# A change to a kernel

A Trainium2 kernel in Tile for eight cores. Each change is traced through the code before it is run; then its result is given, and at the end why.

## The inputs

From the reference program:

~~~python
D_MODEL = 1024
BATCH = 1
SEQ = 256
DEPTH = 2
N_META = 16
HEAD_DIM = 64
N_Q_HEADS = 8
N_KV_HEADS = 2
GROUP = N_Q_HEADS // N_KV_HEADS
ATTN_WIDTH = N_Q_HEADS * HEAD_DIM
KV_WIDTH = N_KV_HEADS * HEAD_DIM
WINDOW = 128
BLOCK = 128
CONV_CH = D_MODEL // 2
CONV_WIDTH = 31
N_BUCKETS = 32
MAX_DISTANCE = 128
D_FF = 2816
N_EXPERTS = 8
TOP_K = 2
D_EXPERT = 1408
N_DENSE = (DEPTH + 1) // 2
N_MOE = DEPTH // 2
ALPHA = (2 * DEPTH) ** 0.25
BETA = (8 * DEPTH) ** -0.25
LN_EPS = 1e-5
Q_END = ATTN_WIDTH
K_END = Q_END + KV_WIDTH
V_END = K_END + KV_WIDTH
GLU_END = V_END + 2 * CONV_CH
GA_END = GLU_END + D_MODEL
GC_END = GA_END + D_MODEL
IN_WIDTH = GC_END
kernel_name = "hybrid_swa_conformer_moe_deepnorm"
_drawn_inputs = setup_float32
def setup_float32(seed: int = 0) -> dict:
    key = jax.random.key(0)
    ks = iter(jax.random.split(key, 32))
    n = lambda shape, s: jax.random.normal(next(ks), shape, jnp.float32) * s
    D = D_MODEL
    return {
        "x": n((BATCH, SEQ, D), 1.0),
        "meta_tokens": n((N_META, D), 1.0),
        "emb_ln_g": 1.0 + n((D,), 0.02),
        "emb_ln_b": n((D,), 0.02),
        "rel_bias": n((N_BUCKETS, N_Q_HEADS), 0.5),
        "w_in": n((DEPTH, D, IN_WIDTH), D ** -0.5),
        "conv_dw": n((DEPTH, CONV_WIDTH, CONV_CH), CONV_WIDTH ** -0.5),
        "conv_b": n((DEPTH, CONV_CH), 0.02),
        "conv_ln_g": 1.0 + n((DEPTH, CONV_CH), 0.02),
        "conv_ln_b": n((DEPTH, CONV_CH), 0.02),
        "sinks": n((DEPTH, N_Q_HEADS), 0.5),
        "w_attn_proj": n((DEPTH, ATTN_WIDTH, D), ATTN_WIDTH ** -0.5),
        "w_conv_proj": n((DEPTH, CONV_CH, D), CONV_CH ** -0.5),
        "w_out": n((DEPTH, D, D), BETA * D ** -0.5),
        "ln1_g": 1.0 + n((DEPTH, D), 0.02),
        "ln1_b": n((DEPTH, D), 0.02),
        "ffn_w_gate": n((N_DENSE, D, D_FF), D ** -0.5),
        "ffn_w_up": n((N_DENSE, D, D_FF), D ** -0.5),
        "ffn_w_down": n((N_DENSE, D_FF, D), BETA * D_FF ** -0.5),
        "router": n((N_MOE, D, N_EXPERTS), D ** -0.5),
        "moe_w_gate": n((N_MOE, N_EXPERTS, D, D_EXPERT), D ** -0.5),
        "moe_w_up": n((N_MOE, N_EXPERTS, D, D_EXPERT), D ** -0.5),
        "moe_w_down": n((N_MOE, N_EXPERTS, D_EXPERT, D), BETA * D_EXPERT ** -0.5),
        "ln2_g": 1.0 + n((DEPTH, D), 0.02),
        "ln2_b": n((DEPTH, D), 0.02),
    }
def setup_float32(seed=0):
    import zlib
    import numpy as np
    out = dict(_drawn_inputs(seed))
    spreads = {}
    factors = {'conv_b': 4.655, 'conv_ln_g': 14.124, 'conv_ln_b': 14.635, 'sinks': 8.0, 'rel_bias': 2.727}
    for name, (base, spread) in spreads.items():
        noise = np.random.default_rng([zlib.crc32(name.encode()), seed]).standard_normal(out[name].shape)
        drawn = base * np.exp(spread * noise) if base else spread * noise
        out[name] = __import__('jax').numpy.asarray(drawn.astype(out[name].dtype))
    for name, factor in factors.items():
        out[name] = (out[name] * factor).astype(out[name].dtype)
    return out
def setup_inputs():
    return {k: jnp.asarray(v).astype(jnp.bfloat16) for k, v in setup_float32(0).items()}
~~~

## The kernel

This version passes the check below.

~~~python
import math
import ml_dtypes
import numpy as np
import concourse.bass as bass
from concourse import mybir
BF = mybir.dt.bfloat16
F32 = mybir.dt.float32
I32 = mybir.dt.int32
AF = mybir.ActivationFunctionType
OP = mybir.AluOpType
AX = mybir.AxisListType
G8 = [list(range(8))]
ALPHA = float((2 * 2) ** 0.25)
EPS = 1e-5
MASK = -30000.0
ORDER = ""
ALL = ("core_a", "core_b", "hbm")
def input_shard_spec():
    return {
        "rel_bias": (None, ALL),
        "conv_dw": (None, None, ALL),
        "conv_b": (None, ALL),
        "conv_ln_g": (None, ALL),
        "conv_ln_b": (None, ALL),
        "sinks": (None, ALL),
        "w_attn_proj": (None, None, ALL),
        "w_conv_proj": (None, None, ALL),
        "w_out": (None, ALL, None),
        "ffn_w_gate": (None, None, ALL),
        "ffn_w_up": (None, None, ALL),
        "ffn_w_down": (None, ALL, None),
        "moe_w_gate": (None, ALL, None, None),
        "moe_w_up": (None, ALL, None, None),
        "moe_w_down": (None, ALL, None, None),
    }
def _bucket(d):
    n = np.maximum(d, 0)
    nf = np.maximum(n, 1).astype(np.float32)
    large = 16 + (np.log(nf / np.float32(16)) / np.float32(np.log(128 / 16)) * 16).astype(np.int32)
    return np.where(n < 16, n, np.minimum(large, 31))
def _onehot():
    dists = [255 - np.arange(384), 271 - np.arange(272)]
    banded = [True, False]
    cols = []
    for d, banded_ in zip(dists, banded):
        m = np.zeros((33, len(d)), np.float32)
        b = _bucket(d)
        bad = ((d < 0) | (d >= 128)) if banded_ else np.zeros(len(d), bool)
        for i in range(len(d)):
            m[32 if bad[i] else b[i], i] = 1.0
        cols.append(m)
    return np.concatenate(cols, 1)
def kernel(tc, ins, outs):
    nc = tc.nc
    from contextlib import ExitStack
    with ExitStack() as es:
        cp = es.enter_context(tc.tile_pool(name="const", bufs=1))
        wp = es.enter_context(tc.tile_pool(name="wts", bufs=1))
        sp = es.enter_context(tc.tile_pool(name="work", bufs=1))
        gp = es.enter_context(tc.tile_pool(name="gath", bufs=1))
        pp = es.enter_context(tc.tile_pool(name="ps", bufs=4, space=bass.MemoryType.PSUM))
        dp = es.enter_context(tc.tile_pool(name="dram", bufs=1, space=bass.MemoryType.DRAM))
        _Kernel(nc, tc, ins, outs, cp, wp, sp, gp, pp, dp).run()
class _Kernel:
    def __init__(self, nc, tc, ins, outs, cp, wp, sp, gp, pp, dp):
        self.nc, self.tc, self.ins, self.outs = nc, tc, ins, outs
        self.cp, self.wp, self.sp, self.gp, self.pp, self.dp = cp, wp, sp, gp, pp, dp
        self.ncoll = 0
    def mm_ps(self, g):
        return self.pp.tile([128, 512], F32, tag=f"mm{g}", bufs=2, name="mm")
    def st_ps(self, g):
        return self.pp.tile([128, 512], F32, tag=f"st{g}", bufs=1, name="st")
    def tp_ps(self, g, n):
        return self.pp.tile([128, n], BF, tag=f"tp{g}", bufs=1, name="tp")
    def wk(self, g, shape, dt, name, tag=None):
        return self.sp.tile(shape, dt, name=name, tag=(tag or name) + str(g))
    def rsqrt(self, out, x, a, e, p=slice(0, 128)):
        self.rsqrt_seed(out, x, a, p)
        self.rsqrt_step(out, x, a, e)
    def rsqrt_seed(self, out, x, a, p=slice(0, 128)):
        nc = self.nc
        nc.scalar.activation(a, x.bitcast(I32), AF.Exp, scale=2 * self.seed_scale, bias=self.seedb[p, 0:1])
        nc.scalar.activation(out, x.bitcast(I32), AF.Exp, scale=self.seed_scale, bias=self.seedb[p, 1:2])
    def rsqrt_step(self, out, x, a, e):
        nc = self.nc
        nc.vector.tensor_tensor(e, a, x, OP.mult)
        nc.vector.scalar_tensor_tensor(a, e, -10.0 / 3.0, e, OP.add, OP.mult)
        nc.vector.scalar_tensor_tensor(out, a, 5.0, out, OP.add, OP.mult)
    def sig2(self, out, t, x):
        self.nc.vector.scalar_tensor_tensor(out, t, 1.0, x, OP.add, OP.mult)
    def coll(self, src, dst, inc_kw, feed=0):
        tc = self.tc
        self.ncoll += 1
        with tc.collective(
            replica_groups=G8, shared_outs=[dst], sems=1, stream=f"x{self.ncoll}"
        ) as cc:
            (r,) = cc.sems
            inc = cc.remote_dma_broadcast_einops(dst, src, remote_sem=r, **inc_kw)
            trig = cc.last_trigger
            cc.wait_inc(r, inc, acquire=[dst])
        while self.lazy and feed > 0:
            size, fn = self.lazy.pop(0)
            feed -= size
            d = fn()
            tc.add_manual_dep(
                d.ins, trig.ins.name,
                mybir.DependencyInfo(mybir.DependencyClass.Sync, mybir.DependencyReason.DATA),
                reason="weights behind the exchange",
            )
    def allgather(self, src, dims, dt, name, tag, feed):
        e = self.gp.tile([128, 8] + dims, dt, name=name, tag=tag)
        self.coll(src, e[:].rearrange("p r a b -> p r (a b)") if len(dims) == 2 else e[:],
                  dict(repeat="R p f -> S p R f"), feed)
        return e
    def interleave(self, gens):
        free = {}
        step = 0
        live = [[t, i, gen, None] for i, (t, gen) in enumerate(gens)]
        while live:
            ready = [e for e in live if e[1] == int(ORDER[step])] if step < len(ORDER) else [e for e in live if e[3] is None or e[3] in self.flags]
            e = min(ready, key=lambda e: (max(e[0], self.flags.get(e[3], 0.0)) + 1.5 * (e[1] == 1), e[1]))
            step += 1
            now = max(e[0], self.flags.get(e[3], 0.0))
            e[3] = None
            self.now = now
            try:
                spec = next(e[2])
            except StopIteration:
                live.remove(e)
                continue
            for eng, cost in spec:
                if eng == "W":
                    e[3] = cost
                elif eng == "F":
                    self.flags[cost] = now
                elif eng == "L":
                    now += cost
                else:
                    now = max(now, free.get(eng, 0.0)) + cost
                    free[eng] = now
                    now += 0.15
            e[0] = now
    def load_consts(self):
        nc, ins, cp, sp = self.nc, self.ins, self.cp, self.sp
        bf = ml_dtypes.bfloat16
        eye = np.eye(128, dtype=np.float32)
        i64 = np.concatenate([np.eye(64), np.eye(64)], 0).astype(np.float32)
        packed = np.concatenate([eye[::-1], i64], 1).astype(bf)
        idc = nc.inline_tensor(eye.astype(bf), name="id_const")
        pk = nc.inline_tensor(np.ascontiguousarray(packed), name="pk_const")
        oh = nc.inline_tensor(np.ascontiguousarray(_onehot().astype(bf)), name="oh_const")
        xa = sp.tile([128, 1024], BF, name="xa", tag="gt0")
        xm = sp.tile([16, 1024], BF, name="xm", tag="part0")
        xb = sp.tile([128, 1024], BF, name="xb", tag="gt1")
        self.xs = [xa, xm, xb]
        idt = cp.tile([128, 128], BF, name="idt")
        nc.scalar.preload_act_table_set("exp_and_others")
        rb = cp.tile([33, 1], BF, name="rb")
        nc.vector.memset(rb[:], MASK)
        ohs = sp.tile([33, 656], BF, name="ohs", tag="mact1")
        ve = cp.tile([16, 128], BF, name="ve")
        put = nc.sync.dma_start
        put(out=xa[:], in_=ins["x"][0, 0:128])
        put(out=xm[:], in_=ins["meta_tokens"][:, :])
        put(out=idt[:], in_=idc[:, :])
        put(out=rb[0:32, :], in_=ins["rel_bias"][:, :])
        put(out=ohs[:], in_=oh[:, :])
        put(out=ve[0:8, :], in_=ins["emb_ln_g"].rearrange("(k p) -> k p", p=128))
        put(out=ve[8:16, :], in_=ins["emb_ln_b"].rearrange("(k p) -> k p", p=128))
        put(out=xb[:], in_=ins["x"][0, 128:256])
        self.ident = idt[:]
        self.ve = ve
        small = nc.gpsimd.dma_start
        self.seed_scale = -0.5 * math.log(2.0) / 2**23
        self.seedb = cp.tile([128, 2], F32, name="seedb")
        nc.vector.memset(self.seedb[:, 0:1], math.log(2.0) * (127 - 0.043))
        nc.vector.memset(self.seedb[:, 1:2], 0.5 * math.log(2.0) * (127 - 0.043) + math.log(0.375))
        self.ones = cp.tile([128, 128], BF, name="ones")
        nc.vector.memset(self.ones[:], 1.0)
        self.avg = cp.tile([128, 128], BF, name="avg")
        nc.vector.memset(self.avg[:], 1.0 / 1024)
        self.cavg = cp.tile([128, 1], BF, name="cavg")
        nc.vector.memset(self.cavg[:], 1.0 / 512)
        self.pk = cp.tile([128, 192], BF, name="pk")
        small(out=self.pk[:], in_=pk[:, :])
        self.rev = self.pk[:, 0:128]
        self.i64 = self.pk[:, 128:192]
        dws = []
        for l in range(2):
            d = cp.tile([16, 128], BF, name=f"dwr{l}")
            nc.vector.memset(d[:], 0.0)
            dws.append(d)
        def dwload(l):
            small(out=dws[l][0:15, :], in_=ins["conv_dw"][l, 0:30].rearrange("(a b) c -> a (b c)", b=2))
            small(out=dws[l][15:16, 0:64], in_=ins["conv_dw"][l, 30:31])
        dwload(0)
        self.vt = cp.tile([96, 128], BF, name="vt")
        nc.vector.memset(self.vt[:], 0.0)
        self.snk = cp.tile([1, 2], BF, name="snk")
        def vecload():
            small(out=self.snk[:], in_=ins["sinks"].rearrange("a b -> b a"))
            row = 64
            for nm in ("conv_b", "conv_ln_g", "conv_ln_b"):
                small(out=self.vt[row:row + 2, 64:128], in_=ins[nm][:, :])
                row += 2
            row = 0
            for nm in ("ln1_g", "ln1_b", "ln2_g", "ln2_b"):
                small(out=self.vt[row:row + 16, :], in_=ins[nm].rearrange("l (k p) -> (l k) p", p=128))
                row += 16
            dwload(1)
        self.vecload = vecload
        self.consts2 = (dws, ohs, rb)
    def bias_vec(self):
        nc, cp = self.nc, self.cp
        dws, ohs, rb = self.consts2
        self.gvt = cp.tile([1, 656], BF, name="gv")
        self.gps = [self.st_ps(0), self.st_ps(1)]
        for (o, n), ps in zip(((0, 384), (384, 272)), self.gps):
            nc.tensor.matmul(ps[0:1, 0:n], lhsT=rb[:], rhs=ohs[:, o:o + n], start=True, stop=True)
    def bias_store(self):
        nc = self.nc
        self.hank = self.cp.tile([128, 400], BF, name="hank")
        for (o, n, w, d), ps in zip(((0, 384, 256, 0), (384, 272, 144, 256)), self.gps):
            nc.scalar.copy(self.gvt[:, o:o + n], ps[0:1, 0:n])
            base = self.gvt[0:1, o:o + n]
            src = bass.AP(tensor=base.tensor, offset=base.offset, ap=[base.ap[0], [1, 128], [1, w]])
            nc.scalar.dma_start(out=self.hank[:, d:d + w], in_=src)
    def bias_mats(self):
        nc, cp = self.nc, self.cp
        ps = self.st_ps(1)
        nc.tensor.matmul(ps[:, 0:400], lhsT=self.rev, rhs=self.hank[:], start=True, stop=True)
        self.bm = [cp.tile([128, 144], BF, name="bm0"), cp.tile([128, 272], BF, name="bm1")]
        nc.scalar.copy(self.bm[0][:, 0:16], ps[:, 384:400])
        nc.scalar.copy(self.bm[0][:, 16:144], ps[:, 128:256])
        nc.scalar.copy(self.bm[1][:, 0:16], ps[:, 256:272])
        nc.scalar.copy(self.bm[1][:, 16:272], ps[:, 0:256])
    def vec_consts(self):
        nc, cp = self.nc, self.cp
        ps = self.tp_ps(1, 96)
        nc.tensor.transpose(ps[:, 0:96], self.vt[:], self.ident[0:96, 0:96])
        self.vec = cp.tile([128, 96], F32, name="vec")
        nc.vector.tensor_copy(self.vec[:], ps[:, 0:96])
        self.cvh = cp.tile([128, 4], F32, name="cvh")
        nc.vector.tensor_scalar(self.cvh[:], self.vec[:, 66:70], 0.5, None, OP.mult)
        self.avec = cp.tile([128, 64], F32, name="avec")
        nc.vector.tensor_scalar(self.avec[:], self.vec[:, 0:64], ALPHA, None, OP.mult)
    def conv_consts(self, l):
        nc, cp = self.nc, self.cp
        dws, _, _ = self.consts2
        ps = self.tp_ps(1, 16)
        nc.tensor.transpose(ps[:, 0:16], dws[l][:], self.ident[0:16, 0:16])
        col = cp.tile([128, 16], F32, name=f"dwc{l}")
        nc.vector.tensor_scalar(col[:], ps[:, 0:16], 0.5, None, OP.mult)
        dg = cp.tile([128, 16, 64], BF, name=f"diag{l}")
        nc.gpsimd.tensor_tensor(
            dg[:],
            self.i64.unsqueeze(1).broadcast_to([128, 16, 64]),
            col[:].unsqueeze(2).broadcast_to([128, 16, 64]),
            OP.mult,
        )
        self.diag.append(dg)
    def load_weights(self):
        nc, tc, ins, wp = self.nc, self.tc, self.ins, self.wp
        pid = nc.sync.partition_id()
        kv = pid // 4
        self.win, self.wac, self.wo = [], [], []
        dma = nc.sync.dma_start
        self.lazy = []
        def later(size, out, in_):
            self.lazy.append((size, lambda: dma(out=out, in_=in_)))
        chain = []
        def now(size, out, in_):
            d = dma(out=out, in_=in_)
            if len(chain) >= 4:
                tc.add_manual_dep(
                    d.ins, chain[-4].ins.name,
                    mybir.DependencyInfo(mybir.DependencyClass.Sync, mybir.DependencyReason.DATA),
                    reason="short weight queue",
                )
            chain.append(d)
        def win(l, put):
            t = wp.tile([128, 8, 576], BF, name=f"win{l}")
            src = ins["w_in"][l].rearrange("(k p) f -> p k f", p=128)
            o = 0
            for st, n in ((pid * 64 + 768, 64), (pid * 64 + 1280, 64), (kv * 64 + 512, 64), (kv * 64 + 640, 64),
                          (pid * 64, 64), (pid * 128 + 1792, 128), (pid * 128 + 2816, 128)):
                put(n * 2 / 128 * 0.73, t[:, :, o:o + n], src[:, :, bass.ds(st, n)])
                o += n
            self.win.append(t)
        def proj(l, put):
            t = wp.tile([128, 8, 128], BF, name=f"wac{l}")
            put(0.73, t[0:64], ins["w_attn_proj"][l].rearrange("(r d) f -> d r f", d=64))
            put(0.73, t[64:128], ins["w_conv_proj"][l].rearrange("(r d) f -> d r f", d=64))
            self.wac.append(t)
            t = wp.tile([128, 1, 1024], BF, name=f"wo{l}")
            put(0.75, t[:, 0], ins["w_out"][l])
            self.wo.append(t)
        win(0, now)
        proj(0, now)
        self.fg = wp.tile([128, 8, 384], BF, name="fg")
        self.fu = wp.tile([128, 8, 384], BF, name="fu")
        self.fd = wp.tile([128, 3, 1024], BF, name="fd")
        for t, nm in ((self.fg, "ffn_w_gate"), (self.fu, "ffn_w_up")):
            nc.vector.memset(t[:, :, 352:384], 0.0)
            src = ins[nm][0].rearrange("(k p) f -> p k f", p=128)
            for k in (0, 4):
                now(1.09, t[:, k:k + 4, 0:352], src[:, k:k + 4])
        nc.vector.memset(self.fd[96:128, 2, :], 0.0)
        now(1.59, self.fd[:, 0:2, :], ins["ffn_w_down"][0, 0:256].rearrange("(k p) f -> p k f", p=128))
        now(0.6, self.fd[0:96, 2, :], ins["ffn_w_down"][0, 256:352])
        win(1, now)
        proj(1, later)
        self.rt = wp.tile([128, 8, 8], BF, name="rt")
        now(0.1, self.rt[:], ins["router"][0].rearrange("(k p) e -> p k e", p=128))
        self.mg = wp.tile([128, 8, 1408], BF, name="mg")
        self.mu = wp.tile([128, 8, 1408], BF, name="mu")
        self.md = wp.tile([128, 11, 1024], BF, name="md")
        for k in range(8):
            for t, nm in ((self.mg, "moe_w_gate"), (self.mu, "moe_w_up")):
                src = ins[nm][0, 0].rearrange("(k p) f -> p k f", p=128)
                later(1.09, t[:, k:k + 1], src[:, k:k + 1])
        src = ins["moe_w_down"][0, 0].rearrange("(k p) f -> p k f", p=128)
        for k in range(11):
            later(0.8, self.md[:, k:k + 1], src[:, k:k + 1])
    def startup(self):
        nc, gp, cp = self.nc, self.gp, self.cp
        xa, xm, xb = self.xs
        vps = self.tp_ps(1, 96)
        nc.tensor.transpose(vps[:, 0:16], self.ve[:], self.ident[0:16, 0:16])
        vec = self.vece = cp.tile([128, 16], F32, name="vece")
        for g, T in ((0, 144), (1, 128)):
            self.h[g] = gp.tile([128, 8, T], BF, name=f"hin{g}", tag=f"eQ{g}")
        mv = cp.tile([128, 2, 3], F32, name="mv")
        rs = cp.tile([128, 5, 3], F32, name="ers")
        nc.vector.memset(mv[:], 1.0)
        junk = self.wk(1, [128, 1024], BF, "junk", tag="part")
        bs = self.wk(0, [128, 2, 6], F32, "bs")
        def act_stats(x, n, i, what=(0, 1)):
            if 0 in what:
                nc.scalar.activation(junk[0:n], x[0:n], AF.Copy, scale=1.0 / 1024, accum_out=mv[0:n, 0, i:i + 1])
            if 1 in what:
                nc.scalar.activation(junk[0:n], x[0:n], AF.Square, scale=1.0 / 32, accum_out=rs[0:n, 3 if i < 2 else 4, i:i + 1])
        def xb_sum():
            act_stats(xb, 128, 2, (0,))
        def xb_sq():
            act_stats(xb, 128, 2, (1,))
        def var(n, i):
            nc.vector.tensor_tensor(rs[0:n, 2, i:i + 1], mv[0:n, 0, i:i + 1], mv[0:n, 0, i:i + 1], OP.mult)
            nc.vector.tensor_tensor(mv[0:n, 1, i:i + 1], rs[0:n, 3 if i < 2 else 4, i:i + 1], rs[0:n, 2, i:i + 1], OP.subtract)
        def norm(x, n, i):
            nc.vector.tensor_scalar(x[0:n, :], x[0:n, :], mv[0:n, 0, i:i + 1], rs[0:n, 1, i:i + 1], OP.subtract, OP.mult)
        def tp4(x, n, k, ps):
            for j in range(4):
                nc.tensor.transpose(ps[:, j * n:j * n + n], x[0:n, (k + j) * 128:(k + j + 1) * 128], self.ident[0:n, 0:n])
        def evac(g, c0, kk, ps, act):
            o = self.h[g][:, kk, c0:c0 + 128]
            src = ps[:, (kk % 4) * 128:(kk % 4) * 128 + 128]
            if act:
                nc.scalar.activation(o, src, AF.Identity, bias=vec[:, 8 + kk:9 + kk], scale=vec[:, kk:kk + 1])
            else:
                nc.vector.tensor_scalar(o, src, vec[:, kk:kk + 1], vec[:, 8 + kk:9 + kk], OP.mult, OP.add)
        mmt = lambda g: self.pp.tile([128, 512], BF, tag=f"mm{g}", bufs=2, name="mmt")
        act_stats(xm, 16, 1)
        self.bias_vec()
        for j in range(2):
            nc.vector.bn_stats(bs[:, j, :], xa[:, j * 512:(j + 1) * 512])
        nc.vector.bn_aggr(mv[:, :, 0], bs[:])
        nc.vector.tensor_copy(vec[:], vps[:, 0:16])
        var(16, 1)
        nc.vector.tensor_scalar(rs[:, 0, 0:2], mv[:, 1, 0:2], EPS, None, OP.add)
        self.rsqrt(rs[:, 1, 0:2], rs[:, 0, 0:2], rs[:, 2, 0:2], rs[:, 3, 0:2])
        self.bias_store()
        xb_sum()
        norm(xa, 128, 0)
        norm(xm, 16, 1)
        pa = [self.tp_ps(0, 512), mmt(0)]
        for i in range(2):
            tp4(xa, 128, 4 * i, pa[i])
        pm = mmt(0)
        for k in range(8):
            nc.tensor.transpose(pm[:, k * 16:k * 16 + 16], xm[0:16, k * 128:(k + 1) * 128], self.ident[0:16, 0:16])
        for k in range(4):
            evac(0, 16, k, pa[0], True)
        for k in range(4, 8):
            evac(0, 16, k, pa[1], False)
        xb_sq()
        hm = self.wk(0, [128, 8, 16], F32, "hm", tag="z")
        c = lambda i: vec[:, i:i + 8].unsqueeze(2).broadcast_to([128, 8, 16])
        nc.vector.tensor_tensor(hm[:], pm[:, 0:128].rearrange("p (k n) -> p k n", n=16), c(0), OP.mult)
        nc.vector.tensor_tensor(self.h[0][:, :, 0:16], hm[:], c(8), OP.add)
        self.conv_consts(0)
        var(128, 2)
        nc.vector.tensor_scalar(rs[:, 0, 2:3], mv[:, 1, 2:3], EPS, None, OP.add)
        self.rsqrt(rs[:, 1, 2:3], rs[:, 0, 2:3], rs[:, 2, 2:3], rs[:, 3, 2:3])
        norm(xb, 128, 2)
        self.vecload()
        def finish_b():
            pb = [self.tp_ps(1, 512), mmt(1)]
            for i in range(2):
                tp4(xb, 128, 4 * i, pb[i])
                yield (("P", 0.5),)
            for k in range(8):
                kk = (k % 2) * 4 + k // 2
                evac(1, 0, kk, pb[kk // 4], kk < 4)
                if k % 2:
                    yield (("D", 0.25),)
        self.finish_b = finish_b
    def own_embed(self, g):
        m = 18 if g == 0 else 16
        hs = self.gp.tile([128, 8, m], F32, name=f"hs0{g}", tag=f"hs{g}", bufs=2)
        for d0, w, base in (((2, 16, 16), (0, 2, 0)) if g == 0 else ((0, 16, 0),)):
            self.nc.vector.tensor_scalar(hs[:, :, d0:d0 + w], self.h[g][:, :, bass.ds(self.pidv * w + base, w)], ALPHA,
                                         None, OP.mult)
        self.hs[g] = hs
    def hk(self, l, g, k, real=False):
        h = self.h[g]
        if l == 0:
            return h[:, k, :]
        return h[:, :, k, 2:18] if (real and g == 0) else h[:, :, k, :]
    def own_ln(self, g, ps, scale, hs, n, gi, bi, name, last=False):
        nc, gp = self.nc, self.gp
        z = self.wk(g, [128, 8, n], F32, f"z{n}", tag="z")
        zb = self.wk(g, [128, 2, 8, n], BF, f"zb{n}", tag="zb2")
        nc.vector.scalar_tensor_tensor(z[:], ps.rearrange("p (k n) -> p k n", n=n), scale, hs, OP.mult, OP.add)
        nc.scalar.activation(zb[:, 1], z[:], AF.Square)
        nc.vector.tensor_copy(zb[:, 0], z[:])
        yield (("D", 0.5), ("A", 0.2))
        st = self.st_ps(g)
        sv = st[:, 0:2 * n].rearrange("p (a n) -> p a n", a=2)
        for k in range(8):
            nc.tensor.matmul(sv, lhsT=self.avg[:], rhs=zb[:, :, k, :], start=k == 0, stop=k == 7)
        yield (("P", 0.2),)
        q = self.wk(g, [128, 6, n], F32, f"lq{n}", tag="lq")
        m, m2, x, r, a, e = (q[:, i] for i in range(6))
        b = lambda v: v.unsqueeze(1).broadcast_to([128, 8, n])
        c = lambda v, i: v[:, i:i + 8].unsqueeze(2).broadcast_to([128, 8, n])
        nc.vector.tensor_copy(m, sv[:, 0])
        nc.vector.tensor_tensor(m2, m, m, OP.mult)
        nc.vector.scalar_tensor_tensor(x, sv[:, 1], EPS, m2, OP.add, OP.subtract)
        yield (("D", 0.6),)
        self.rsqrt_seed(r, x, a)
        nc.vector.tensor_tensor(z[:], z[:], b(m), OP.subtract)
        yield (("A", 0.4), ("D", 0.1))
        nc.vector.tensor_tensor(e, a, x, OP.mult)
        yield (("D", 0.2),)
        nc.vector.scalar_tensor_tensor(a, e, -10.0 / 3.0, e, OP.add, OP.mult)
        nc.vector.tensor_tensor(z[:], z[:], c(self.vec, gi), OP.mult)
        nc.vector.scalar_tensor_tensor(r, a, 5.0, r, OP.add, OP.mult)
        yield (("D", 0.4),)
        nc.vector.tensor_tensor(z[:], z[:], b(r), OP.mult)
        yield (("D", 0.3),)
        hb = self.wk(g, [128, 8, n], BF, f"hb{n}", tag="hb")
        nc.vector.tensor_tensor(hb[:], z[:], c(self.vec, bi), OP.add)
        yield (("D", 0.3),)
        self.ln_out = hb, z, (name, n, bi)
        self.ln_out = hb, z, (name, n, bi)
    def keep_h(self, g):
        _, z, (name, n, bi) = self.ln_res[g]
        hn = self.gp.tile([128, 8, n], F32, name=name, tag=f"hs{g}", bufs=2)
        self.nc.vector.scalar_tensor_tensor(
            hn[:], z[:], ALPHA, self.avec[:, bi:bi + 8].unsqueeze(2).broadcast_to([128, 8, n]), OP.mult, OP.add
        )
        self.hs[g] = hn
    def mixer(self, l, g):
        nc, sp, gp = self.nc, self.sp, self.gp
        S = self.S[l]
        W = self.win[l]
        T = 144 if g == 0 else 128
        t0 = 0 if g == 0 else 144
        off = 16 if (l == 1 and g == 0) else 0
        Tq = T - off
        mixed = l == 1 and g == 0
        inter = l == 0 and g == 0
        rj = lambda ap, j: ap.rearrange("p (r j) -> p r j", j=j)
        def nat(dst, d0, src):
            if not mixed:
                return [(dst[:, d0:d0 + T], src)]
            s = rj(src, 18)
            return [(rj(dst[:, d0 + 16:d0 + 144], 16), s[:, :, 2:18]), (rj(dst[:, d0:d0 + 16], 2), s[:, :, 0:2])]
        def proj(ps, c0, n, real=False):
            t = ps if l == 0 else rj(ps, 18 if (mixed and not real) else 16)
            for k in range(8):
                nc.tensor.matmul(t, lhsT=W[:, k, c0:c0 + n], rhs=self.hk(l, g, k, real), start=k == 0, stop=k == 7)
        pv, pk = self.mm_ps(g), self.mm_ps(g)
        proj(pv[:, 0:T], 0, 128)
        yield (("P", 1.0),)
        th = self.wk(g, [64, 144], F32, "th")
        nc.scalar.activation(th[:, 0:T], pv[64:128, 0:T], AF.Tanh, scale=0.5)
        X, kv, V = S["X"], S["kv"], S["V"]
        for (d, s), (_, t) in zip(nat(X[0:64], 30 + t0, pv[0:64, 0:T]), nat(X[0:64], 30 + t0, th[:, 0:T])):
            self.sig2(d, t, s)
        nc.scalar.copy(X[64:128, 29 + t0:29 + t0 + T], X[0:64, 30 + t0:30 + t0 + T])
        yield (("A", 0.3), ("D", 0.3), ("F", f"x{l}{g}"))
        proj(pk[:, 0:T], 128, 128)
        yield (("P", 0.5), ("W", f"x{l}0"))
        hi = slice(64, 128)
        c0 = t0 + off
        ps = self.mm_ps(g)
        for i in range(15):
            nc.tensor.matmul(ps[64:128, 0:Tq], lhsT=self.diag[l][:, i, :], rhs=X[:, 2 * i + c0:2 * i + c0 + Tq],
                             start=i == 0, stop=False)
        nc.tensor.matmul(ps[64:128, 0:Tq], lhsT=self.diag[l][0:64, 15, :], rhs=X[0:64, 30 + c0:30 + c0 + Tq],
                         start=False, stop=True)
        yield (("P", 1.9),)
        for d, s in nat(kv, t0, pk[:, 0:T]):
            nc.vector.tensor_copy(d, s)
        yield (("D", 0.2),)
        zc = self.wk(g, [128, 144], F32, "zc")
        cb = self.vec[hi, 64 + l:65 + l]
        zb = self.wk(g, [128, 2, 144], BF, "zb")
        nc.vector.tensor_scalar(zb[hi, 0, 0:Tq], ps[hi, 0:Tq], cb, None, OP.add)
        nc.scalar.activation(zb[hi, 1, 0:Tq], ps[hi, 0:Tq], AF.Square, bias=cb)
        nc.vector.tensor_scalar(zc[hi, 0:Tq], ps[hi, 0:Tq], cb, None, OP.add)
        yield (("D", 0.6), ("A", 0.3))
        pq = self.mm_ps(g)
        proj(pq[0:64, 0:Tq], 256, 64, True)
        yield (("P", 1.0),)
        ns = 2 if inter else 1
        st = self.st_ps(g)
        for a in range(2):
            nc.tensor.matmul(st[:, a * ns:a * ns + 1], lhsT=zb[hi, a, Tq - 128:Tq], rhs=self.cavg[hi, :], start=True, stop=True)
            if inter:
                nc.tensor.matmul(st[0:16, 2 * a + 1:2 * a + 2], lhsT=zb[hi, a, 0:16], rhs=self.cavg[hi, :], start=True, stop=True)
        if inter:
            sb = self.cst0
            nc.vector.tensor_copy(sb[:, 0:4:2], st[:, 0:4:2])
            nc.vector.tensor_copy(sb[0:16, 1:4:2], st[0:16, 1:4:2])
        else:
            sb = self.wk(g, [128, 2], F32, "cst")
            nc.vector.tensor_copy(sb[:], st[:, 0:2])
        sg = self.allgather(sb[:], [2 * ns], F32, f"sg{l}{g}", f"csg{g}", 1.5)
        self.flags[f"sg{l}{g}"] = self.now + 3.0
        yield (("P", 0.3), ("D", 0.1))
        tp = self.tp_ps(g, 128)
        vsrc = kv[hi, t0:t0 + T]
        if g == 0:
            nc.tensor.transpose(tp[0:16, 0:64], vsrc[:, 0:16], self.ident[hi, 64:128])
            nc.tensor.transpose(tp[:, 64:128], vsrc[:, 16:144], self.ident[hi, 64:128])
        else:
            nc.tensor.transpose(tp[:, 0:64], vsrc, self.ident[hi, 64:128])
        qT = self.wk(g, [64, 144], BF, "qT")
        nc.scalar.activation(qT[:, 0:Tq], pq[0:64, 0:Tq], AF.Copy, scale=0.125)
        if g == 0:
            nc.scalar.copy(V[0:16, 0, :], tp[0:16, 0:64])
            nc.scalar.copy(V[:, 1, :], tp[:, 64:128])
        else:
            nc.scalar.copy(V[:, 2, :], tp[:, 0:64])
        yield (("P", 0.3), ("A", 0.3), ("F", f"kv{l}{g}"), ("W", f"kv{l}0" if l or g else "bias"))
        send = self.wk(g, [128, 144], BF, "send")
        nk = 144 if g == 0 else 272
        real_dst, meta_dst = send[:, 0:128], None
        if inter:
            s3 = rj(send[:, :], 18)
            real_dst, meta_dst = s3[:, :, 2:18], s3[:, :, 0:2]
        tiles = [(16 - off if g == 0 else 0, 128, nk)]
        if inter:
            tiles.append((0, 16, 16))
        tail = [None]
        for q0, nq, nkk in tiles:
            sc = self.mm_ps(g)
            nc.tensor.matmul(sc[0:nq, 0:nkk], lhsT=qT[:, q0:q0 + nq], rhs=kv[0:64, 0:nkk], start=True, stop=False)
            bm = self.bm[g][:, 0:nkk] if nq == 128 else self.bm[0][:, 16:32]
            nc.tensor.matmul(sc[0:nq, 0:nkk], lhsT=self.ident[:, 0:nq], rhs=bm, start=False, stop=True)
            nc.tensor.matmul(sc[0:nq, nkk:nkk + 1], lhsT=self.ones[0:1, 0:nq], rhs=self.snk[:, l:l + 1], start=True, stop=True)
            yield (("P", 0.4),)
            nm = self.wk(g, [128, 1], F32, "nm")
            nc.vector.tensor_reduce(nm[0:nq], sc[0:nq, 0:nkk + 1], AX.X, OP.max, negate=True)
            P = self.wk(g, [128, 273], BF, "P")
            sm = self.wk(g, [128, 1], F32, "sm")
            yield (("D", 0.3),)
            nc.scalar.activation(P[0:nq, 0:nkk + 1], sc[0:nq, 0:nkk + 1], AF.Exp, bias=nm[0:nq], accum_out=sm[0:nq])
            yield (("A", 0.4),)
            nc.vector.reciprocal(sm[0:nq], sm[0:nq])
            nc.vector.tensor_scalar(P[0:nq, 0:nkk], P[0:nq, 0:nkk], sm[0:nq], None, OP.mult)
            yield (("D", 0.4),)
            chunks = [(0, 0, 16)]
            if nkk > 16:
                chunks.append((1, 16, 128))
            if nkk > 144:
                chunks.append((2, 144, 128))
            tp = self.tp_ps(g, 384)
            PT = self.wk(g, [128, 3, 128], BF, "PT")
            for c, o, n in chunks:
                nc.tensor.transpose(tp[0:n, c * 128:c * 128 + nq], P[0:nq, o:o + n], self.ident[0:nq, 0:nq])
            yield (("D", 0.4), ("P", 0.3))
            nc.vector.tensor_copy(PT[0:16, 0, 0:nq], tp[0:16, 0:nq])
            if len(chunks) > 1:
                nc.scalar.copy(PT[:, 1:len(chunks), :], tp[:, 128:128 * len(chunks)].rearrange("p (a b) -> p a b", b=128))
            yield (("D", 0.1), ("A", 0.3))
            po = self.st_ps(g)
            for i, (c, o, n) in enumerate(chunks):
                nc.tensor.matmul(po[0:64, 0:nq], lhsT=V[0:n, c, :], rhs=PT[0:n, c, 0:nq], start=i == 0,
                                 stop=i == len(chunks) - 1)
            yield (("A", 0.3), ("P", 0.3))
            if nq == 128:
                nc.scalar.copy(real_dst[0:64], rj(po[0:64, 0:128], 16) if inter else po[0:64, 0:128])
            else:
                nc.scalar.copy(meta_dst[0:64], rj(po[0:64, 0:16], 2))
            yield (("A", 0.3),)
        pg = self.mm_ps(g)
        for j in range(2):
            proj(pg[:, j * Tq:(j + 1) * Tq], 320 + 128 * j, 128, True)
            yield (("P", 0.5),)
        tg = self.wk(g, [128, 2, 144], F32, "tg")
        if inter:
            for j in range(2):
                t3, p1 = rj(tg[:, j, :], 18), pg[:, j * 144:(j + 1) * 144]
                nc.scalar.activation(t3[:, :, 2:18], rj(p1[:, 16:144], 16), AF.Tanh, scale=0.5)
                nc.scalar.activation(t3[:, :, 0:2], rj(p1[:, 0:16], 2), AF.Tanh, scale=0.5)
        else:
            nc.scalar.activation(tg[:, :, 0:Tq], pg[:, 0:2 * Tq].rearrange("p (a b) -> p a b", a=2), AF.Tanh, scale=0.5)
        yield (("A", 0.2),)
        if l == 0:
            self.own_embed(g)
        else:
            self.keep_h(g)
        yield (("D", 0.2), ("W", f"sg{l}{g}"))
        q = self.wk(g, [128, 7, ns], F32, f"cq{ns}", tag="cq")
        nc.vector.tensor_reduce(q[:, 0:2].rearrange("p a b -> p (a b)"), sg[:].rearrange("p r f -> p f r"), AX.X, OP.add)
        nc.vector.tensor_tensor(q[:, 2], q[:, 0], q[:, 0], OP.mult)
        nc.vector.scalar_tensor_tensor(q[:, 3], q[:, 1], EPS, q[:, 2], OP.add, OP.subtract)
        yield (("D", 0.5),)
        self.rsqrt_seed(q[:, 4], q[:, 3], q[:, 5])
        yield (("A", 0.4),)
        self.rsqrt_step(q[:, 4], q[:, 3], q[:, 5], q[:, 6])
        yield (("D", 0.6),)
        st = self.st_ps(g)
        for a, row in ((0, 0), (1, 4)):
            o = a * Tq
            nc.tensor.matmul(st[hi, o + Tq - 128:o + Tq], lhsT=q[:, row, 0:1].broadcast_to([128, 64]), rhs=self.identf[:],
                             start=True, stop=True)
            if inter:
                nc.tensor.matmul(st[hi, o:o + 16], lhsT=q[0:16, row, 1:2].broadcast_to([16, 64]),
                                 rhs=self.identf[0:16, 0:16], start=True, stop=True)
        yield (("P", 0.6),)
        m2 = self.wk(g, [128, 144], F32, "cm2")
        v = (hi, slice(0, Tq))
        nc.vector.tensor_tensor(zc[v], zc[v], st[hi, 0:Tq], OP.subtract)
        nc.vector.tensor_tensor(zc[v], zc[v], st[hi, Tq:2 * Tq], OP.mult)
        yield (("D", 0.6),)
        nc.scalar.activation(m2[v], zc[v], AF.Tanh, scale=self.cvh[hi, l:l + 1], bias=self.cvh[hi, 2 + l:3 + l])
        nc.vector.tensor_scalar(zc[v], zc[v], self.cvh[hi, l:l + 1], self.cvh[hi, 2 + l:3 + l], OP.mult, OP.add)
        yield (("D", 0.6), ("A", 0.4))
        if inter:
            for d, lo, n, j in ((real_dst, 16, 128, 16), (meta_dst, 0, 16, 2)):
                self.sig2(d[hi], rj(m2[hi, lo:lo + n], j), rj(zc[hi, lo:lo + n], j))
        else:
            self.sig2(send[v], m2[v], zc[v])
        e = self.allgather(send[:, 0:Tq], [Tq], BF, f"e2{l}{g}", f"eP{g}", 1.5)
        yield (("D", 0.3), ("L", 2.2))
        ya, yc = self.mm_ps(g), self.mm_ps(g)
        for r in range(8):
            nc.tensor.matmul(ya[:, 0:Tq], lhsT=self.wac[l][0:64, r, :], rhs=e[0:64, r, :], start=r == 0, stop=r == 7)
        yield (("P", 0.6),)
        for r in range(8):
            nc.tensor.matmul(yc[:, 0:Tq], lhsT=self.wac[l][64:128, r, :], rhs=e[64:128, r, :], start=r == 0, stop=r == 7)
        yield (("P", 1.2),)
        m1 = self.wk(g, [128, 144], F32, "m1")
        m3 = self.wk(g, [128, 144], F32, "m3")
        mix = self.wk(g, [128, 1, 144], BF, "mix")
        self.sig2(m1[:, 0:Tq], tg[:, 0, 0:Tq], ya[:, 0:Tq])
        yield (("D", 0.3),)
        self.sig2(m3[:, 0:Tq], tg[:, 1, 0:Tq], yc[:, 0:Tq])
        nc.vector.tensor_tensor(mix[:, 0, 0:Tq], m1[:, 0:Tq], m3[:, 0:Tq], OP.add)
        yield (("D", 0.8),)
        yield from self.down(l, g, mix[:, :, 0:Tq], self.wo[l], 1, Tq, f"e3{l}{g}")
        n = Tq // 8
        hs = self.hs[g]
        o = hs.shape[2] - n
        yield from self.own_ln(g, self.down_ps[g], 0.5, hs[:, :, o:o + n], n, 8 * l, 16 + 8 * l, f"h1{l}{g}")
        self.ln_res[g] = self.ln_out
        hb = self.ln_out[0]
        self.h[g] = self.allgather(hb[:].rearrange("p k n -> p (k n)"), [8, n], BF, f"e4{l}{g}", f"eR{g}", 1.5)
        yield (("L", 0.1),)
        if l == 1:
            if g == 0:
                self.rtf = self.cp.tile([128, 8, 8], F32, name="rtf")
                nc.scalar.copy(self.rtf[:], self.rt[:])
            yield from self.route(g, self.ln_out[1])
        self.keep_h(g)
        yield (("L", 2.2),)
    def down(self, l, g, act, wd, nb, T, name, scale=None):
        nc, gp = self.nc, self.gp
        n8 = T // 8
        part = self.wk(g, [128, 8, 8, n8], BF, f"part{T}", tag="part")
        pv = part[:].rearrange("p s k n -> p k s n")
        per = 512 // T
        for i, j0 in enumerate(range(0, 8, per)):
            n = min(per, 8 - j0)
            ps = self.mm_ps(g)
            for j in range(n):
                for b in range(nb):
                    nc.tensor.matmul(ps[:, j * T:(j + 1) * T], lhsT=wd[:, b, (j0 + j) * 128:(j0 + j + 1) * 128],
                                     rhs=act[:, b, :], start=b == 0, stop=b == nb - 1)
                if nb > 1:
                    yield (("P", 0.07 * nb),)
            src = ps[:, 0:n * T].rearrange("p (a s b) -> p a s b", s=8, b=n8)
            if scale is not None:
                nc.vector.tensor_tensor(pv[:, j0:j0 + n], src, scale, OP.mult)
            elif i % 2:
                nc.vector.tensor_copy(pv[:, j0:j0 + n], src)
            else:
                nc.scalar.copy(pv[:, j0:j0 + n], src)
            yield (("P", 0.07 * n * nb), ("A", 0.0))
        e = gp.tile([128, 8, T], BF, name=name, tag=f"eP{g}")
        self.coll(part[:].rearrange("p s k n -> p s (k n)"), e[:], dict(rearrange="R p S f -> S p R f"), 1.5)
        yield (("D", 0.6), ("L", 2.2))
        ps = self.mm_ps(g)
        for r in range(8):
            nc.tensor.matmul(ps[:, 0:T], lhsT=self.ident, rhs=e[:, r, :], start=r == 0, stop=r == 7)
        self.down_ps[g] = ps[:, 0:T]
        yield (("P", 0.7),)
    def after(self, l, g, n):
        yield from self.own_ln(g, self.down_ps[g], 1.0, self.hs[g][:], n, 32 + 8 * l, 48 + 8 * l, f"h2{l}{g}", l == 1)
        self.ln_res[g] = self.ln_out
        hb = self.ln_out[0]
        if l == 0:
            self.h[g] = self.allgather(hb[:].rearrange("p k n -> p (k n)"), [8, n], BF, f"e6{l}{g}", f"eQ{g}", 1.5)
            yield (("L", 2.2),)
        else:
            yield from self.store(g, hb)
    def ffn(self, g):
        nc = self.nc
        T = 144 if g == 0 else 128
        act = self.wk(g, [128, 3, T], BF, f"fact{T}", tag="fact")
        pg, pu = self.mm_ps(g), self.mm_ps(g)
        t = self.wk(g, [128, 3 * T], F32, f"ft{T}", tag="ft")
        for ps, w in ((pg, self.fg), (pu, self.fu)):
            for b in range(3):
                o = ps[:, b * T:(b + 1) * T].rearrange("p (r j) -> p r j", r=8)
                for k in range(8):
                    nc.tensor.matmul(o, lhsT=w[:, k, b * 128:(b + 1) * 128], rhs=self.h[g][:, :, k, :], start=k == 0,
                                     stop=k == 7)
                yield (("P", 0.5),)
            if ps is pg:
                nc.scalar.activation(t[:], pg[:, 0:3 * T], AF.Tanh, scale=0.5)
                yield (("A", 0.5),)
                self.sig2(t[:], t[:], pg[:, 0:3 * T])
                yield (("D", 0.5),)
        nc.vector.scalar_tensor_tensor(act[:].rearrange("p a b -> p (a b)"), t[:], 0.5, pu[:, 0:3 * T], OP.mult, OP.mult)
        yield (("D", 0.5),)
        yield from self.down(0, g, act, self.fd, 3, T, f"e50{g}")
        yield from self.after(0, g, T // 8)
    def route(self, g, z):
        nc, gp = self.nc, self.gp
        h = self.wk(g, [128, 8, 16], F32, "hf")
        nc.vector.tensor_tensor(h[:], z[:], self.vec[:, 24:32].unsqueeze(2).broadcast_to([128, 8, 16]), OP.add)
        ps = self.st_ps(g)
        for k in range(8):
            nc.tensor.matmul(ps[0:16, 0:8], lhsT=h[:, k, :], rhs=self.rtf[:, k, :], start=k == 0, stop=k == 7)
        q = self.wk(g, [16, 40], F32, "rq")
        yield (("D", 0.2), ("P", 0.2))
        lg, top, ex, cw, s = q[:, 0:8], q[:, 8:16], q[:, 16:24], q[:, 24:32], q[:, 32:40]
        nc.vector.tensor_copy(lg, ps[0:16, 0:8])
        nc.vector.max(top, lg)
        nc.vector.tensor_scalar(s[:, 0:1], top[:, 0:1], -1.0, None, OP.mult)
        yield (("D", 0.5),)
        nc.scalar.activation(ex, lg, AF.Exp, bias=s[:, 0:1])
        nc.scalar.activation(s[:, 1:2], top[:, 1:2], AF.Exp, bias=s[:, 0:1])
        yield (("A", 0.4),)
        nc.vector.tensor_scalar(s[:, 1:2], s[:, 1:2], 1.0, None, OP.add)
        nc.vector.reciprocal(s[:, 2:3], s[:, 1:2])
        nc.vector.scalar_tensor_tensor(cw, lg, top[:, 1:2], ex, OP.is_ge, OP.mult)
        nc.vector.tensor_scalar(cw, cw, s[:, 2:3], 0.5, OP.mult, OP.mult)
        cg = gp.tile([128, 8], F32, name=f"cg{g}")
        self.coll(cw, cg[:], dict(repeat="R p f -> S (R p) f"))
        self.cw[g] = cg
        yield (("D", 0.7),)
    def moe(self, g):
        nc = self.nc
        act = self.wk(g, [128, 11, 128], BF, "mact")
        crep = self.wk(g, [128, 128], F32, "crep")
        T = 128
        h = self.h[g]
        for b0 in range(0, 11, 4):
            n = min(4, 11 - b0)
            pg, pu = self.mm_ps(g), self.mm_ps(g)
            for ps, w in ((pg, self.mg), (pu, self.mu)):
                for b in range(n):
                    o = ps[:, b * T:(b + 1) * T].rearrange("p (r j) -> p r j", r=8)
                    for k in range(8):
                        nc.tensor.matmul(o, lhsT=w[:, k, (b0 + b) * 128:(b0 + b + 1) * 128],
                                         rhs=h[:, :, k, :], start=k == 0, stop=k == 7)
                    yield (("P", 0.45),)
                if ps is pg:
                    t = self.wk(g, [128, 512], F32, "gt")
                    nc.scalar.activation(t[:, 0:n * T], pg[:, 0:n * T], AF.Tanh, scale=0.5)
                    yield (("A", 0.5),)
                    self.sig2(t[:, 0:n * T], t[:, 0:n * T], pg[:, 0:n * T])
                    yield (("D", 0.5),)
            nc.vector.tensor_tensor(act[:, b0:b0 + n, :].rearrange("p a b -> p (a b)"), t[:, 0:n * T], pu[:, 0:n * T], OP.mult)
            yield (("D", 0.5),)
            if b0 == 0:
                mine = self.wk(g, [128, 1], F32, "mine")
                nc.vector.tensor_copy(mine[:], self.cw[g][:, bass.ds(self.pidv, 1)])
                st = self.st_ps(g)
                nc.tensor.matmul(st[:, 0:128], lhsT=mine[:].broadcast_to([128, 128]), rhs=self.identf[:], start=True,
                                 stop=True)
                yield (("D", 0.1), ("P", 0.4))
                nc.vector.tensor_copy(crep[:], st[:, 0:128])
                yield (("D", 0.2),)
        yield (("D", 0.6),)
        yield from self.down(1, g, act, self.md, 11, 128, f"e51{g}",
                             crep[:].rearrange("p (s b) -> p s b", s=8).unsqueeze(1).broadcast_to([128, 4, 8, 16]))
        yield from self.after(1, g, 16)
    def store(self, g, hb):
        nc, gp = self.nc, self.gp
        ps = self.tp_ps(g, 1024)
        for k in range(8):
            nc.tensor.transpose(ps[0:16, k * 128:(k + 1) * 128], hb[:, k, :], self.ident)
        yield (("P", 0.5),)
        o = self.wk(g, [16, 1024], BF, "o", tag="part")
        nc.vector.tensor_copy(o[:, 0:512], ps[0:16, 0:512])
        nc.scalar.copy(o[:, 512:1024], ps[0:16, 512:1024])
        e = gp.tile([128, 1024], BF, name=f"e6o{g}", tag=f"eQ{g}")
        self.coll(o[:], e[:], dict(repeat="R p f -> S (R p) f"))
        nc.sync.dma_start(out=self.outs[0][0, g * 128:(g + 1) * 128, :], in_=e[:])
        yield (("L", 2.0),)
    def group(self, g):
        if g == 1:
            yield from self.finish_b()
        yield from self.mixer(0, g)
        yield from self.ffn(g)
        yield from self.mixer(1, g)
        if g == 0:
            while self.lazy:
                self.lazy.pop(0)[1]()
        yield from self.moe(g)
    def consts(self):
        nc, cp = self.nc, self.cp
        self.vec_consts()
        yield (("P", 0.1), ("D", 0.3))
        yield (("L", 3.5),)
        self.bias_mats()
        yield (("P", 0.3), ("A", 0.7), ("F", "bias"))
        yield (("L", 4.0),)
        self.conv_consts(1)
        yield (("D", 0.1),)
    def run(self):
        nc, tc, cp, gp = self.nc, self.tc, self.cp, self.gp
        E = mybir.EngineType
        self.flags = {}
        self.now = 0.0
        self.diag = []
        self.h, self.hs, self.cw, self.ln_res, self.down_ps = ([None, None] for _ in range(5))
        with tc.manual_schedule(engines={E.PE, E.Activation, E.DVE}):
            self.load_consts()
            self.load_weights()
            self.pidv = nc.vector.partition_id()
            self.cst0 = cp.tile([128, 4], F32, name="cst0")
            nc.vector.memset(self.cst0[:], 0.0)
            self.S = []
            for l in range(2):
                self.S.append({
                    "X": gp.tile([128, 304], BF, name=f"X{l}"),
                    "kv": gp.tile([128, 272], BF, name=f"kv{l}"),
                    "V": gp.tile([128, 3, 64], BF, name=f"V{l}"),
                })
                nc.vector.memset(self.S[l]["X"][:, 0:30], 0.0)
            self.identf = cp.tile([128, 128], F32, name="identf")
            nc.gpsimd.tensor_copy(self.identf[:], self.ident)
            self.startup()
            self.interleave([(11.0, self.group(0)), (11.8, self.group(1)), (12.5, self.consts())])
~~~

## The check

Each version is built for the chip and then run in the instruction-level simulator with its race detector on. The run must end, and the outputs must be finite and agree with the reference within bounds. A version can fail by a data race, a semaphore race, a deadlock, NaN or inf, wrong values, a read of memory that it has not written, or a refusal by the build. The simulator fills memory that was never written with NaN and refuses most reads of bytes that still belong to an earlier tile. Tile gives a tile its slot at its first write; tiles of one tag take their slots in the order in which the code first writes them, while other ready work may be reordered; a deadlock over slots is found when the kernel is built. The race detector takes semaphore waits and drains, with what follows from them, as order. Queue order serves between TensorE's matmuls and transposes, except in the row-tile case below; on another engine it does not order a compute instruction's write after an earlier compute instruction's read, whatever the distance. It also counts as data races, when nothing orders them, two engines on one PSUM bank and 32-partition quadrant, reads included; two matmuls from different row tiles of one tiling mode into one bank and quadrant; and two Pool instructions in which different Q7 cores both read or both write the same 16 partitions, the cores being counted from each operand's start partition. A wait on an engine's compute instruction covers its earlier compute instructions. Most reads of SBUF or PSUM bytes last written under another tensor's name are refused, padding included.

## Change 1, to the kernel above

~~~diff
--- before.py
+++ after.py
@@ -13,7 +13,7 @@
 ALPHA = float((2 * 2) ** 0.25)
 EPS = 1e-5
 MASK = -30000.0
-ORDER = ""
+ORDER = "0022021110101101000011101000011000010001010011000010011100100111011111100002110000101010100110110000001111110100111000000000000000110111102110111011110101011010010011111000110100010000011100100110111100100100110010101111111011010100010110110011001000000101101010110110000101100001110011101101110110010101101111101100100001000011110101110010010101000010101111011011000000110010111111011"
 ALL = ("core_a", "core_b", "hbm")
 def input_shard_spec():
     return {
@@ -222,6 +222,7 @@
         self.hank = self.cp.tile([128, 400], BF, name="hank")
         for (o, n, w, d), ps in zip(((0, 384, 256, 0), (384, 272, 144, 256)), self.gps):
             nc.scalar.copy(self.gvt[:, o:o + n], ps[0:1, 0:n])
+        for o, n, w, d in ((0, 384, 256, 0), (384, 272, 144, 256)):
             base = self.gvt[0:1, o:o + n]
             src = bass.AP(tensor=base.tensor, offset=base.offset, ap=[base.ap[0], [1, 128], [1, w]])
             nc.scalar.dma_start(out=self.hank[:, d:d + w], in_=src)
~~~

### Trace

1. Hunk 1 sets `ORDER` from empty to a string of 0, 1 and 2. `interleave` now takes the generator to advance from it instead of from the time estimate and the `W` flags. It can touch everything shared between the generators, among it `X`, `kv`, `V`, `diag`, `vec`, `bm`, `rtf`, `lazy`, `ln_out`, and tags `tp1`/`st1`. Hunk 2 splits the `bias_store` loop: both copies into `gvt`, then both DMAs into `hank`.

2. Does the string ever name a finished generator? Then `min` would get an empty list and the build would raise. Count the yields.
 - `mixer(0,0)`: 9, two attention tiles of 8, 15 to `m3`, `down` 3+2, `own_ln` 8, then 2: 55.
 - `mixer(0,1)`: one tile, `down` 2+2: 46. `mixer(1,g)`: the same plus 4 for `route`: 50.
 - `ffn`: 31 and 30. `moe`: 13+11+9+1+12+10 = 56. `finish_b`: 6.
 - Group 0: 55+31+50+56 = 192. Group 1: 6+46+30+50+56 = 188. `consts`: 5.

3. Counted in tens, the string holds 192 zeros, 188 ones and 5 twos, 385 in all. That is every yield exactly once. The three `StopIteration` calls fall to the fallback branch; no last spec carries `W`, so `e[3] is None` admits each one.

4. The digits bypass `W`. Does group 1 read layer 0 halos too early? Its convolution is one number 10, at index 22, by which ten zeros have passed. Group 0 writes `X` in its step 2, `kv` in 5 and `V` in 9. All three precede group 1's reads.

5. Layer 1: group 1's convolution is one 86, at index 190, after 100 zeros. Group 0 writes `X` at 88, `kv` at 91 and `V` at 95. Attention (one 92) comes later still. Closed by the counts.

6. Constants: `vec_consts` is at index 2 and `bias_mats` at index 5, both before any attention. `self.diag.append(dg)` for layer 1 runs at the fifth two, index 138, with 76 zeros behind it; group 0 indexes `diag[1]` in its step 90. There is no IndexError.

7. Can `consts` take a PSUM slot that group 1 still needs? At indices 2 and 5 group 1 has not started; the first one is at index 6. The startup tiles in `tp1` and `st1` have had their readers written: `nc.vector.tensor_copy(vec[:], vps[:, 0:16])`, the `nc.vector.tensor_scalar` into `col` in `conv_consts(0)`, and the copies into `gvt`. At index 138 group 1 has done 58 steps, so it is in its `ffn`, which holds no `tp1` tile. The remaining working tags carry the group number. Executing the traced order one instruction at a time is therefore feasible, so PE, ACT and DVE form no cycle.

8. `route(g, self.ln_out[1])` reads an attribute both groups share, after `yield (("L", 0.1),)`. Can the other group overwrite it in between? Group 0 sets it at zero 131 (index 252) and reads at zero 132 (index 254). Index 253 is one 118, whereas group 1 ends layer norms at its steps 51, 82, 127 and in `moe`. In the other direction, ones 127 and 128 are at indices 271 and 273; the zero between is about number 140, and group 0's ends are 54, 86, 131 and 191. Both reads get their own `z`. Other uses go through `ln_res[g]` and `hb`, assigned with no yield in between.

9. `rtf` is made in group 0's step 132. Group 1 uses it from one 128 (index 273), after about 140 zeros.

10. Weights: the first exchange with feed 1.5 pops sizes 0.73, 0.73 and 0.75, so `wac1` and `wo1` are written early. The other 27 pieces go about two per exchange, and group 0 would flush any rest at its step 137. Group 1 enters `moe` at one 133, around index 283, after more than 137 zeros. The reads follow the writes.

11. Hunk 2: the DMAs sit on ACT's queue behind both copies, and issue order alone would not order the data. Tile tracks the `gvt` writes and adds the waits. The reads span columns 0–382 and 384–654, and `hank` receives 0–255 and 256–399, disjoint. `ps` is not used in the second loop, and PE's wait for `hank` in `bias_mats` depends on nothing later.

12. Exchanges are numbered in trace order, which is the same on all cores; how their ready signals are queued is not printed. The riskiest access is the shared `ln_out`, closed by index 253 being group 1's step 118. No fault was found, so the forecast is a pass.

Verdict before the run: it passes the check (chance of passing: 92 in 100).

### Result

The version passed the check.

## Why change 1 passed

A near version deadlocked:

~~~text
concourse.bass_interp.DeadlockException: Deadlock detected!
Tile e300_645 (needed by I-647, InstRemoteDMABroadcastHostgenTriggerAnt from kernel.py::94) is waiting for a slot of tag 'eP0' of pool 'gath' (bufs=1); all of that tag's slots are held by e200_584.
Tile e301_878 (needed by I-880, InstRemoteDMABroadcastHostgenTriggerAnt from kernel.py::94) is waiting for a slot of tag 'eP1' of pool 'gath' (bufs=1); all of that tag's slots are held by e201_759.
Tile tp_331 (needed by I-332, InstMatmult from kernel.py::241) is waiting for a slot of tag 'tp1' of pool 'ps' (bufs=1); all of that tag's slots are held by tp_321.
[cut]
~~~

From that version to this one:

~~~diff
--- before.py
+++ after.py
@@ -14,5 +14,5 @@
 EPS = 1e-5
 MASK = -30000.0
-ORDER = "0001121212001000002110112000000000110000001110"
+ORDER = "0022021110101101000011101000011000010001010011000010011100100111011111100002110000101010100110110000001111110100111000000000000000110111102110111011110101011010010011111000110100010000011100100110111100100100110010101111111011010100010110110011001000000101101010110110000101100001110011101101110110010101101111101100100001000011110101110010010101000010101111011011000000110010111111011"
 ALL = ("core_a", "core_b", "hbm")
 def input_shard_spec():
~~~

The weakest place is the single PSUM slot of tag `tp1`, shared by `vec_consts` and `finish_b`. The new `ORDER` starts `0022021110`: the twos at indices 2, 3 and 5 issue `vec_consts`, an empty step and `bias_mats` before the first one, at index 6, creates `pb = [self.tp_ps(1, 512), mmt(1)]`. No copy out of `pb[0]` then stands behind an instruction that needs its slot.

The near string starts `000112121200`. The one at 3 fills `pb[0]` and the one at 4 `pb[1]`; the two at 5 issues the `vec_consts` transpose, which needs the same slot. Of the copies out of `pb[0]`, ones at 6 and 8 issue only those of kk 0 and 1, on ScalarE. The two at 9 issues `bias_mats`: its matmul queues on TensorE behind the waiting transpose, and its `nc.scalar.copy` calls into `bm` queue on ScalarE ahead of the copies of kk 2 and 3. The transpose waits for those copies, they wait behind the `bm` copies, and these wait for the matmul behind the transpose.

The message fits: `tp_331`, needed by I-332, waits for `tp1` held by `tp_321`, likely `pb[0]`. The `eP0` and `eP1` waits are likely consequences, since `ya` and `yc` read those tiles on the stalled TensorE. The deciding rule, in-order engines under `manual_schedule` with one slot for `tp1`, comes from the code and the message.

On a chip. No chip run of this version is shown, and a pass in the simulator leaves that open.

The trace in hindsight. The forecast was right. Step 7 decided it: the first twos issue before group 1 starts, and the fifth, at index 138, meets group 1 after 58 steps, inside its `ffn`, which uses no `tp1`. Recounted, the string has 385 entries, 192 zeros, 188 ones and 5 twos, and the yields match. Also confirmed are one 86 at index 190 after 100 zeros, and index 253 as one 118. The hedged figures are exactly 141 zeros before index 273, and index 284 for one 133. Step 12 left open how ready signals are queued, which is not printed; the pass settles that for the simulator only.

To carry over. When a fixed order replaces a scheduler between generators on in-order engines, find for each one-slot tag the last reader of the old tile and check that no instruction queued ahead of it waits, even through another engine, for the next tile of that tag. Count the yields to see which code each entry really issues.
